# Spread stage takes a fourth hidden group ahead, with computed schedules for splitting, multiplying, loading and storing its chunks

A Trainium2 kernel in raw Bass, reviewed for correctness before it was run.

## The reference

~~~python
import math
import jax, jax.numpy as jnp
from jax import lax
import numpy as np
D_MODEL = 1024
BATCH = 1
SEQ = 512
DEPTH = 2
N_BRANCH = 4
BRANCH_WIDTH = D_MODEL // 2
POOL_WINDOWS = (2, 4, 8, 16)
POOL_GROUPS = len(POOL_WINDOWS)
POOL_GROUP_DIM = BRANCH_WIDTH // POOL_GROUPS
HGRN_HEAD_DIM = 128
HGRN_HEADS = BRANCH_WIDTH // HGRN_HEAD_DIM
HGRN_CHUNK = 64
GMLP_CHUNK = 128
GMLP_GROUPS = 4
GMLP_GROUP_DIM = BRANCH_WIDTH // GMLP_GROUPS
FOX_HEAD_DIM = 128
FOX_HEADS = BRANCH_WIDTH // FOX_HEAD_DIM
FOX_BLOCK = 128
N_IN = BRANCH_WIDTH * (1 + 4 + 2 + 3) + FOX_HEADS
PEER_HEADS = 8
PEER_N_KEYS = 128
PEER_N_EXPERTS = PEER_N_KEYS * PEER_N_KEYS
PEER_TOPK = 16
PEER_QUERY_DIM = 256
PEER_HALF = PEER_QUERY_DIM // 2
PEER_BLOCK = 128
ALPHA = (2.0 * DEPTH) ** 0.25
BETA = (8.0 * DEPTH) ** -0.25
LN_EPS = 1e-5
RMS_EPS = 1e-6
NEG_BIG = -1e30
kernel_name = "hybrid_pool_hgrn2_gmlp_fox_peer_deepnorm"
def layer_norm(x, g, b):
    xf = x.astype(jnp.float32)
    mu = jnp.mean(xf, -1, keepdims=True)
    var = jnp.mean(jnp.square(xf - mu), -1, keepdims=True)
    return ((xf - mu) * lax.rsqrt(var + LN_EPS) * g + b).astype(x.dtype)
def rms_norm(x, g):
    xf = x.astype(jnp.float32)
    return xf * lax.rsqrt(jnp.mean(jnp.square(xf), -1, keepdims=True) + RMS_EPS) * g
def pool_mixer(p, pool_w, pool_scale):
    B, S, _ = p.shape
    pf = p.astype(jnp.float32)
    cs = jnp.cumsum(pf, axis=1)
    cs = jnp.concatenate([jnp.zeros_like(cs[:, :1]), cs], axis=1)
    t1 = jnp.arange(1, S + 1, dtype=jnp.float32)[None, :, None]
    outs = []
    for g, w in enumerate(POOL_WINDOWS):
        sl = slice(g * POOL_GROUP_DIM, (g + 1) * POOL_GROUP_DIM)
        cg = cs[..., sl]
        lo = jnp.pad(cg[:, :S + 1 - w], ((0, 0), (w - 1, 0), (0, 0)))
        mean = (cg[:, 1:] - lo) / jnp.minimum(t1, float(w))
        outs.append(mean - pf[..., sl])
    d = jnp.stack(outs, axis=2).astype(p.dtype)
    y = jnp.einsum('bsgc,gcd->bsgd', d, pool_w).reshape(B, S, BRANCH_WIDTH)
    return y * pool_scale
def hgrn2_mixer(q, f_raw, i, g, lb, norm_g):
    B, S, _ = q.shape
    H, Dh, C = HGRN_HEADS, HGRN_HEAD_DIM, HGRN_CHUNK
    n = S // C
    zf = f_raw.astype(jnp.float32)
    k = (1.0 - lb) * jax.nn.sigmoid(-zf)
    log_f = jnp.log1p(-k)
    def chunks(z):
        return z.astype(jnp.float32).reshape(B, n, C, H, Dh).transpose(1, 0, 3, 2, 4)
    mask = jnp.tril(jnp.ones((C, C), bool))[None, None, :, :, None]
    def step(state, inp):
        qc, kc, vc, lc = inp
        b = jnp.cumsum(lc, axis=2)
        o_inter = jnp.einsum('bhtk,bhkv->bhtv', qc * jnp.exp(b), state)
        diff = b[:, :, :, None, :] - b[:, :, None, :, :]
        decay = jnp.exp(jnp.where(mask, diff, NEG_BIG))
        a = jnp.einsum('bhtk,bhtsk,bhsk->bhts', qc, decay, kc)
        o = o_inter + jnp.einsum('bhts,bhsv->bhtv', a, vc)
        b_last = b[:, :, -1:, :]
        new_state = jnp.exp(b_last[:, :, 0, :, None]) * state + jnp.einsum(
            'bhsk,bhsv->bhkv', kc * jnp.exp(b_last - b), vc)
        return new_state, o
    s0 = jnp.zeros((B, H, Dh, Dh), jnp.float32)
    _, o = lax.scan(step, s0, (chunks(jax.nn.silu(q.astype(jnp.float32))), chunks(k), chunks(i), chunks(log_f)))
    o = o.transpose(1, 0, 3, 2, 4).reshape(B, S, H, Dh)
    o = rms_norm(o, norm_g).reshape(B, S, BRANCH_WIDTH)
    return (o * jax.nn.silu(g.astype(jnp.float32))).astype(q.dtype)
def gmlp_mixer(u, v, ln_g, ln_b, ws, bs):
    B, S, _ = u.shape
    n = S // GMLP_CHUNK
    u = jax.nn.gelu(u)
    v = layer_norm(jax.nn.gelu(v), ln_g, ln_b)
    vc = v.reshape(B, n, GMLP_CHUNK, GMLP_GROUPS, GMLP_GROUP_DIM)
    ws_causal = ws * jnp.tril(jnp.ones((GMLP_CHUNK, GMLP_CHUNK), ws.dtype))
    s = jnp.einsum('gts,bnsgc->bntgc', ws_causal, vc) + bs.T[None, None, :, :, None]
    return u * s.reshape(B, S, BRANCH_WIDTH)
def fox_mixer(q, k, v, f_logit):
    B, S, _ = q.shape
    H, Dh, Bq = FOX_HEADS, FOX_HEAD_DIM, FOX_BLOCK
    nb = S // Bq
    c = jnp.cumsum(jax.nn.log_sigmoid(f_logit.astype(jnp.float32)), axis=1).transpose(0, 2, 1)
    qh = q.reshape(B, S, H, Dh).transpose(0, 2, 1, 3) * (Dh ** -0.5)
    kh = k.reshape(B, S, H, Dh).transpose(0, 2, 1, 3)
    vh = v.reshape(B, S, H, Dh).transpose(0, 2, 1, 3)
    qb = qh.reshape(B, H, nb, Bq, Dh).transpose(2, 0, 1, 3, 4)
    cb = c.reshape(B, H, nb, Bq).transpose(2, 0, 1, 3)
    pos_k = jnp.arange(S)
    def block(args):
        qi, ci, blk = args
        pos_q = blk * Bq + jnp.arange(Bq)
        logits = jnp.einsum('bhtd,bhsd->bhts', qi.astype(jnp.float32), kh.astype(jnp.float32))
        logits = logits + ci[..., None] - c[:, :, None, :]
        logits = jnp.where(pos_q[:, None] >= pos_k[None, :], logits, NEG_BIG)
        p = jax.nn.softmax(logits, axis=-1)
        return jnp.einsum('bhts,bhsd->bhtd', p.astype(vh.dtype), vh)
    o = lax.map(block, (qb, cb, jnp.arange(nb)))
    return o.transpose(1, 0, 3, 2, 4).reshape(B, S, BRANCH_WIDTH)
def token_mixer_block(x, w_in, b_fox_f, pool_w, pool_scale, lb, hgrn_norm_g,
                      gmlp_ln_g, gmlp_ln_b, gmlp_ws, gmlp_bs, w_gate, b_gate, w_branch, w_out):
    B, S, D = x.shape
    W = BRANCH_WIDTH
    h = jnp.einsum('bsd,dn->bsn', x, w_in)
    splits = [W * j for j in range(1, 11)]
    (p_in, hq, hf, hi, hg, gu, gv, fq, fk, fv, ff) = jnp.split(h, splits, axis=-1)
    a = pool_mixer(p_in, pool_w, pool_scale)
    b = hgrn2_mixer(hq, hf, hi, hg, lb, hgrn_norm_g)
    c = gmlp_mixer(gu, gv, gmlp_ln_g, gmlp_ln_b, gmlp_ws, gmlp_bs)
    d = fox_mixer(fq, fk, fv, ff + b_fox_f)
    br = jnp.stack([a, b, c, d], axis=2)
    gates = jax.nn.sigmoid(jnp.einsum('bsd,dn->bsn', x, w_gate) + b_gate).reshape(B, S, N_BRANCH, D)
    merged = jnp.einsum('bsmw,mwd,bsmd->bsd', br, w_branch, gates)
    return jnp.einsum('bsd,de->bse', merged, w_out)
def peer_ffn(x, wq, keys, u_tab, v_tab):
    B, S, D = x.shape
    T = B * S
    xt = x.reshape(T, D)
    q = jnp.einsum('td,dn->tn', xt, wq).reshape(T, PEER_HEADS, 2, PEER_HALF).astype(jnp.float32)
    s1 = jnp.einsum('thd,hkd->thk', q[:, :, 0], keys[0].astype(jnp.float32))
    s2 = jnp.einsum('thd,hkd->thk', q[:, :, 1], keys[1].astype(jnp.float32))
    v1, i1 = lax.top_k(s1, PEER_TOPK)
    v2, i2 = lax.top_k(s2, PEER_TOPK)
    cand = (v1[..., :, None] + v2[..., None, :]).reshape(T, PEER_HEADS, PEER_TOPK * PEER_TOPK)
    cidx = (i1[..., :, None] * PEER_N_KEYS + i2[..., None, :]).reshape(T, PEER_HEADS, PEER_TOPK * PEER_TOPK)
    top_s, pos = lax.top_k(cand, PEER_TOPK)
    eidx = jnp.take_along_axis(cidx, pos, axis=-1)
    gate = jax.nn.softmax(top_s, axis=-1).astype(x.dtype)
    nblk = T // PEER_BLOCK
    def blk(args):
        xb, eb, gb = args
        hidden = jax.nn.gelu(jnp.einsum('td,thkd->thk', xb, u_tab[eb]))
        return jnp.einsum('thk,thkd->td', gb * hidden, v_tab[eb])
    y = lax.map(blk, (xt.reshape(nblk, PEER_BLOCK, D),
                      eidx.reshape(nblk, PEER_BLOCK, PEER_HEADS, PEER_TOPK),
                      gate.reshape(nblk, PEER_BLOCK, PEER_HEADS, PEER_TOPK)))
    return y.reshape(B, S, D)
def setup_inputs(seed: int = 0) -> dict:
    key = jax.random.key(seed)
    ks = jax.random.split(key, 24)
    f32 = jnp.float32
    L, D, W = DEPTH, D_MODEL, BRANCH_WIDTH
    def nrm(k, shape, scale):
        return jax.random.normal(k, shape, f32) * scale
    return {
        "x": nrm(ks[0], (BATCH, SEQ, D), 1.0),
        "w_in": nrm(ks[1], (L, D, N_IN), D ** -0.5),
        "b_fox_f": nrm(ks[2], (L, FOX_HEADS), 0.1),
        "pool_w": nrm(ks[3], (L, POOL_GROUPS, POOL_GROUP_DIM, POOL_GROUP_DIM), POOL_GROUP_DIM ** -0.5),
        "pool_scale": 1.0 + nrm(ks[4], (L, W), 0.02),
        "hgrn_lb_logits": nrm(ks[5], (L, W), 0.1),
        "hgrn_norm_g": 1.0 + nrm(ks[6], (L, HGRN_HEAD_DIM), 0.02),
        "gmlp_ln_g": 1.0 + nrm(ks[7], (L, W), 0.02),
        "gmlp_ln_b": nrm(ks[8], (L, W), 0.02),
        "gmlp_ws": nrm(ks[9], (L, GMLP_GROUPS, GMLP_CHUNK, GMLP_CHUNK), 0.02),
        "gmlp_bs": 1.0 + nrm(ks[10], (L, GMLP_GROUPS, GMLP_CHUNK), 0.01),
        "w_gate": nrm(ks[11], (L, D, N_BRANCH * D), D ** -0.5),
        "b_gate": nrm(ks[12], (L, N_BRANCH * D), 0.02),
        "w_branch": nrm(ks[13], (L, N_BRANCH, W, D), BETA * W ** -0.5),
        "w_out": nrm(ks[14], (L, D, D), BETA * D ** -0.5),
        "ln1_g": 1.0 + nrm(ks[15], (L, D), 0.02),
        "ln1_b": nrm(ks[16], (L, D), 0.02),
        "peer_wq": nrm(ks[17], (L, D, PEER_HEADS * PEER_QUERY_DIM), D ** -0.5),
        "peer_keys": nrm(ks[18], (L, 2, PEER_HEADS, PEER_N_KEYS, PEER_HALF), PEER_HALF ** -0.5),
        "peer_u": nrm(ks[19], (L, PEER_N_EXPERTS, D), D ** -0.5),
        "peer_v": nrm(ks[20], (L, PEER_N_EXPERTS, D), BETA),
        "ln2_g": 1.0 + nrm(ks[21], (L, D), 0.02),
        "ln2_b": nrm(ks[22], (L, D), 0.02),
    }
def reference(x, w_in, b_fox_f, pool_w, pool_scale, hgrn_lb_logits, hgrn_norm_g, gmlp_ln_g, gmlp_ln_b,
              gmlp_ws, gmlp_bs, w_gate, b_gate, w_branch, w_out, ln1_g, ln1_b, peer_wq, peer_keys,
              peer_u, peer_v, ln2_g, ln2_b):
    p_lb = jax.nn.softmax(hgrn_lb_logits.astype(jnp.float32), axis=0)
    lower_bounds = jnp.cumsum(p_lb, axis=0) - p_lb[0]
    for l in range(DEPTH):
        mix = token_mixer_block(x, w_in[l], b_fox_f[l], pool_w[l], pool_scale[l], lower_bounds[l],
                                hgrn_norm_g[l], gmlp_ln_g[l], gmlp_ln_b[l], gmlp_ws[l], gmlp_bs[l],
                                w_gate[l], b_gate[l], w_branch[l], w_out[l])
        x = layer_norm(ALPHA * x + mix, ln1_g[l], ln1_b[l])
        ffn = peer_ffn(x, peer_wq[l], peer_keys[l], peer_u[l], peer_v[l])
        x = layer_norm(ALPHA * x + ffn, ln2_g[l], ln2_b[l])
    return x
_drawn_inputs = setup_inputs
def setup_inputs(seed=0):
    import zlib
    import numpy as np
    out = dict(_drawn_inputs(seed))
    spreads = {}
    factors = {'b_fox_f': 3.092,
     'pool_scale': 3.573,
     'hgrn_lb_logits': 8.0,
     'hgrn_norm_g': 4.133,
     'gmlp_ln_g': 29.332,
     'gmlp_ln_b': 29.96,
     'gmlp_bs': 14.59,
     'b_gate': 4.354}
    for name, (base, spread) in spreads.items():
        noise = np.random.default_rng([zlib.crc32(name.encode()), seed]).standard_normal(out[name].shape)
        drawn = base * np.exp(spread * noise) if base else spread * noise
        out[name] = __import__('jax').numpy.asarray(drawn.astype(out[name].dtype))
    for name, factor in factors.items():
        out[name] = (out[name] * factor).astype(out[name].dtype)
    return out
~~~

## The kernel before

This version passed the check below.

Parts that the change does not touch are left out, as marked.

~~~python
import math
from contextlib import ExitStack
import concourse.bass as bass
from concourse import mybir
F32 = mybir.dt.float32
F32R = mybir.dt.float32r
U32 = mybir.dt.uint32
U16 = mybir.dt.uint16
ALU = mybir.AluOpType
ACT = mybir.ActivationFunctionType
AX = mybir.AxisListType.X
ds = bass.ds
P = 128
D_MODEL = 1024
SEQ = 512
DEPTH = 2
KT = D_MODEL // P
NT = SEQ // P
W = D_MODEL // 2
WT = W // P
POOL_WINDOWS = (2, 4, 8, 16)
PEER_HEADS = 8
TOPK = 16
PAIRS = PEER_HEADS * TOPK
N_LISTS = 2 * PEER_HEADS
ALPHA = (2.0 * DEPTH) ** 0.25
LN_EPS = 1e-5
RMS_EPS = 1e-6
NEG_BIG = -1e30
LOWEST = -3.0e38
FOX_SCALE = float(P) ** -0.5
LEVELS = (64, 32, 16, 8)
FORGET_ROWS = (0, 32, 64, 96)
DIAG = 8
EC = 4
NG = P // EC
FAR = P
TD = SEQ - FAR
DT = TD // P
TB = 32
NTB = TD // TB
AHEAD_ROUTE = 12
AHEAD_SPREAD = 3
SPLIT_AHEAD = 2
MADE_FIRST = 2
SPLIT_FIRST = 3
NG_AHEAD = AHEAD_ROUTE + AHEAD_SPREAD
NG_FULL = NG - NG_AHEAD
GATES_EARLY = 6
GATES_AHEAD = 16
GATE0_AT = (1408, 2432)
N_EXPERTS = P * P
RING = 5
FAR_DOTS = (13,) * 8 + (12,) * 2
FAR_PER_GROUP = FAR_DOTS + (13,) * 6 + (4,) * 11 + (3,) * 2 + (0,) * 2
WIDE = 4
N_CAND = WIDE * TOPK + (TOPK - WIDE) * WIDE
T_POOL, T_HQ, T_GU, T_FQ, T_HF, T_FK = range(6)
N_HI, N_HG, N_GV, N_FV = range(4)
W_IN_ORDER = (0, 1, 5, 7, 2, 8, 3, 4, 6, 9)
def make_link(eng, sem, start=0):
    done = [0]
    def link(ins):
        done[0] += 1
        ins.then_inc(sem, 1)
        eng.wait_ge(sem, start + done[0])
    link.done = done
    return link
def as_f32(v):
    return v.bitcast(F32)
def matmul_split(nc, out, lhsT, rhs, first, last):
    (lh, ll), (rh, rl) = lhsT, rhs
    nc.tensor.matmul(out, lh, rl, start=first, stop=False)
    nc.tensor.matmul(out, lh, rh, start=False, stop=False)
    return nc.tensor.matmul(out, ll, rh, start=False, stop=last)
def matmul_high(nc, out, high, rhs, first):
    rh, rl = rhs
    nc.tensor.matmul(out, high, rl, start=first, stop=False)
    nc.tensor.matmul(out, high, rh, start=False, stop=False)
def build_program(nc, a):
    with ExitStack() as whole:
        class Signals:
            def __init__(self):
                self.named, self.held = {}, ExitStack()
            def __call__(self, name):
                if name not in self.named:
                    self.named[name] = self.held.enter_context(nc.semaphore(name))
                return self.named[name]
            def clear(self, pool):
                for signal in self.named.values():
                    pool.sem_clear(signal)
            def release(self):
                self.held.close()
        sem = Signals()
        layers_seen = {}
        def sb(ctx, name, shape, dt=F32, side="left"):
            n = layers_seen[name] = layers_seen.get(name, -1) + 1
            return ctx.enter_context(nc.sbuf_tensor(f"{name}_{n}" if n else name, shape, dt, side=side))
        bank = [whole.enter_context(nc.psum_tensor(f"bank{i}", [P, 512], F32)) for i in range(8)]
        pool_rc = sb(whole, "pool_rc", [P, WT, 16])
# ... lines 101 to 187 left out
        class Norm:
# ... lines 189 to 196 left out
            def tokens(self, t):
                return self.x_near[:, t - 1, :] if t else x_far[:]
            def normalize(self, dve, link, t, add, before=lambda half: None):
                s, V = self.s, nc.vector
                tok = self.tokens(t)
# ... lines 202 to 219 left out
            def root(self, act, t):
                act.wait_ge(self.s["var_ready"], t + 1)
                nc.scalar.activation(self.std[:, t:t + 1], self.std[:, t:t + 1], ACT.Sqrt).then_inc(self.s["std_ready"], 1)
            def turn(self, t):
                for half in range(2):
                    for q in range(4):
# ... lines 226 to 228 left out
                    tr.then_inc(self.s["turned"], 1)
            def high(self, act, t):
                for half in range(2):
                    act.wait_ge(self.s["turned"], 2 * t + half + 1)
                    nc.scalar.activation(xh[:, 4 * half:4 * half + 4, t * P:(t + 1) * P],
                                         bank[2 * t + half][:].rearrange("p (q n) -> p q n", q=4), ACT.Copy).then_inc(self.s["high_done"], 1)
            def low(self, dve, t):
                for half in range(2):
                    part = (slice(None), slice(4 * half, 4 * half + 4), slice(t * P, (t + 1) * P))
                    dve.wait_ge(self.s["high_done"], 2 * t + half + 1)
                    nc.vector.tensor_tensor(xl[part], bank[2 * t + half][:].rearrange("p (q n) -> p q n", q=4), as_f32(xh[part]),
                                            ALU.subtract).then_inc(self.s["low_done"], 1)
# ... lines 241 to 243 left out
        def enter_stage(layer, projT, projN, w_ff, ffT, peer_before, load_next, first_block, gate0_raw, gate0, signals):
            n_T, n_N = 3, 2
            n_pairs = n_T + n_N
            with ExitStack() as ctx:
# ... lines 248 to 265 left out
                with nc.Block() as block:
                    @block.sync
                    def _(sp):
                        def load(j, b):
                            for r in range(2):
                                if 2 * j + b:
                                    sp.wait_ge(w_low, 4 * j + 2 * b + r - 1)
                                sp.dma_start(raw[:, r], a["w_in"][layer, block_of(j, b)][:, 4 * r:4 * r + 4, :]).then_inc(loaded[r], 16)
                        def store(t):
                            if layer:
                                sp.wait_ge(s["x_ready"], t + 1)
# ... lines 277 to 311 left out
                    def _(pe):
                        def turn(t):
                            if layer:
                                pe.wait_ge(s["x_ready"], t + 1)
# ... lines 316 to 319 left out
                            norm.turn(t)
                        def first(t, b):
                            tok = slice(t * P, (t + 1) * P)
                            for k in range(KT):
# ... lines 324 to 362 left out
                        mm.then_inc(mm_done, 1)
                    def keep_first(eng, copy, parity, t):
                        eng.wait_ge(mm_done, 2 * t + parity + 1)
                        copy(projN[:, parity, t, :], bank[2 * t + parity][:]).then_inc(kept[parity], 1)
                    def pairs_after_first(eng, split, copy, scaled, parity):
                        def out(j, b, dst, first, copy=copy):
                            for n in range(4 * b + parity, 4 * b + 4, 2):
                                eng.wait_ge(mm_done, 8 * j + n + 1)
                                copy(dst[:, 2 * (j - first) + n // 4, n % 4, :], bank[n][:]).then_inc(kept[parity], 1)
                        if layer:
                            eng.wait_ge(s["x_out"], 16 * NT)
                        with eng.Fori(1, n_T) as j:
                            out(j, 0, projT, 1)
# ... lines 376 to 385 left out
                    def _(act):
                        def copy(o, i):
                            return nc.scalar.activation(o, i, ACT.Copy)
                        def scaled(o, i):
                            return nc.scalar.activation(o, i, ACT.Copy, scale=FOX_SCALE)
                        def high(j, b):
                            if isinstance(j, int) and j == 1:
                                act.wait_ge(mm_done, 7 + b)
# ... lines 394 to 421 left out
                    def _(dve):
# ... lines 423 to 425 left out
                        def scaled(o, i):
                            return nc.vector.tensor_scalar(o, i, FOX_SCALE, None, ALU.mult)
                        def low(j, b):
                            for r in range(2):
                                dve.wait_ge(w_high, 4 * j + 2 * b + r + 1)
# ... lines 431 to 463 left out
        def query_stage(layer, merged, early, keys, mixed, qT, load_next, raw, wo_in):
            with ExitStack() as ctx:
# ... lines 466 to 479 left out
                with nc.Block() as block:
                    @block.sync
                    def _(sp):
# ... lines 483 to 488 left out
                        sp.dma_start(norm.b_row, a["ln1_b"][layer].partition_broadcast(P)).then_inc(s["rows_in"], 16)
                        def load(n):
                            for r in range(2):
                                if n == 0:
# ... lines 493 to 495 left out
                                sp.dma_start(wq_raw[:, r], a["peer_wq"][layer, n][:, 4 * r:4 * r + 4, :]).then_inc(loaded[r], 16)
                        def store(t):
                            sp.wait_ge(s["x_ready"], t + 1)
                            sp.dma_start(a["x_mid"][:, t - 1], norm.tokens(t)).then_inc(s["x_out"], 16)
# ... lines 500 to 509 left out
                    def _(pe):
                        def first_projection():
                            for k in range(KT):
# ... lines 513 to 515 left out
                                for left, right, low in ((mh, wo_h, None), (ml, wo_h, mixed_low), (mh, wo_l, wo_low)):
                                    if low is not None:
                                        pe.wait_ge(low, k + 1)
                                    for j in range(4):
                                        t, half = j // 2, j % 2
# ... lines 521 to 524 left out
                        def out_projection(t, part):
# ... lines 526 to 530 left out
                            mm.then_inc(s["sum_ready"] if part else wo_half, 1)
                        def turn(t):
                            pe.wait_ge(s["x_ready"], t + 1)
                            norm.turn(t)
                        def half_tokens(n, part):
                            b, cols, tok = n // 4, slice(n % 4 * P, (n % 4 + 1) * P), slice(part * 2 * P, (part + 1) * 2 * P)
                            pe.wait_ge(s["low_done"], 4 * part + 4 if part else max(4, n + 1))
                            for k in range(KT):
                                if n % 4 == 0 and k % 4 == 0 and part == 0:
# ... lines 540 to 560 left out
                        for n in range(8):
# ... lines 562 to 568 left out
                            mm.then_inc(mm_done, 1)
                    def keep(eng, copy, i, b, parity):
                        for n in range(4 * b + parity, 4 * b + 4, 2):
                            eng.wait_ge(mm_done, 8 * i + n + 1)
                            copy(qT[:, 2 * i + b, n % 4, :], bank[n][:]).then_inc(kept[parity], 1)
                    @block.scalar
                    def _(act):
                        def copy(o, i):
                            return nc.scalar.activation(o, i, ACT.Copy)
                        def high(i, b):
                            if i:
                                act.wait_ge(mm_done, 4 * b + 4)
# ... lines 581 to 608 left out
                    def _(dve):
                        link = make_link(dve, s["chain"])
                        def copy(o, i):
                            return nc.vector.tensor_copy(o, i)
                        def low(i, b, parts=range(2)):
                            for r in parts:
                                dve.wait_ge(w_high, 4 * i + 2 * b + r + 1)
# ... lines 616 to 651 left out
        for layer in range(DEPTH):
            with ExitStack() as upper:
# ... lines 654 to 688 left out
                def first_u(stage, group):
                    def load(sp, r):
                        half = slice(EC // 2 * r, EC // 2 * (r + 1))
                        sp.dma_start(ur[:, half], a["peer_u"][layer, group, :, half]).then_inc(peer(f"{stage}_u_in{r}"), 16)
                    return load
                far = Far(nc, a, layer, sb, peer, upper, x_far)
# ... lines 695 to 722 left out
def merge_stage(nc, a, layer, sb, sem, bank, projT, xh, xl, spare, first_w, first_branch, merged, wo_raw, wo_in, clear_entered):
    KW = KT + WT
    with ExitStack() as ctx:
# ... lines 726 to 746 left out
        added = sem("mg_added")
        def units(eng, m, body):
            if m < 2:
                for n in range(KT):
# ... lines 751 to 758 left out
        THIRD_AT = KT + 1
# ... lines 760 to 778 left out
        with nc.Block() as block:
            @block.sync
            def _(sp):
                sp.dma_start(b_gate[:], a["b_gate"][layer]).then_inc(bias_in, 16)
                def load(n, m, dt, b):
                    sp.dma_start(raw[:, b, needed(n)], a["w_merge"][layer, m, dt, :, needed(n)]).then_inc(loaded[b], 16)
                def load_logits(n):
# ... lines 786 to 814 left out
            def _(pe):
                pe.sem_inc(br_mm, 2)
                for m in range(4):
                    if m:
                        pe.wait_ge(br_low, branches_rounded(m))
                    branch = [[high_of(m, k) for k in range(WT)], [brl[:, m % 2, k, :] for k in range(WT)]]
                    def multiply(n, dt, b):
                        if isinstance(n, int) and n == 0:
                            pe.wait_ge(w_high, 1)
# ... lines 824 to 857 left out
            def _(act):
                act.sem_inc(gated, 2)
                def split_branch(m, parts=None):
# ... lines 861 to 864 left out
                    for part in parts or [slice(0, WT)]:
                        nc.scalar.activation(brh[:, m % 2, part], projT[:, m, part], ACT.Copy).then_inc(br_high, 1)
                def high(n, b):
                    act.wait_ge(br_mm, n + 1)
                    if isinstance(n, int) and n in (GATES_AHEAD, GATES_AHEAD + 1):
# ... lines 870 to 876 left out
                for m in range(4):
                    if m in (0, 2):
                        split_branch(m + 1)
                    def sigmoids(n, dt, b, last=False):
                        here = isinstance(n, int) and n < GATES_AHEAD
                        if here:
# ... lines 883 to 900 left out
            def _(dve):
                V = nc.vector
# ... lines 903 to 905 left out
                def split_branch(m, k=None):
# ... lines 907 to 916 left out
                    for k in range(WT):
                        dve.wait_ge(br_high, k + 1)
                        V.tensor_tensor(brl[:, 0, k], projT[:, 0, k], as_f32(high_of(0, k)), ALU.subtract).then_inc(br_low, 1)
                def low(n, b):
                    dve.wait_ge(w_high, n + 1)
                    V.tensor_tensor(wl[:, b, needed(n)], raw_of(n, b), as_f32(wh[:, b, needed(n)]),
                                    ALU.subtract).then_inc(w_low, 1)
                split_branch(0)
                for m in range(4):
                    if m in (0, 2):
                        split_branch(m + 1)
                    def products(n, dt, b, last=False):
                        dve.wait_ge(gated, n + 3)
                        dve.wait_ge(br_mm, n + 3)
# ... lines 931 to 950 left out
class HiddenAhead:
    def __init__(self, nc, a, layer, ctx, sb, sem, bank, x, u, load_next, stage, first, groups, next_stage):
        self.nc, self.a, self.layer, self.bank, self.x, self.first = nc, a, layer, bank, x, first
        self.ur, self.uh, self.ul = u
# ... lines 955 to 964 left out
    def load(self, sp, n, r):
        H = EC // 2
        sp.wait_ge(self.u_low, EC * n + H * r + H)
        sp.dma_start(self.ur[:, H * r:H * r + H],
                     self.a["peer_u"][self.layer, NG_FULL + self.first + n, :, H * r:H * r + H]).then_inc(self.u_in[r], 16)
    def store(self, sp, n, r):
        H = EC // 2
        sp.wait_ge(self.h_act, EC * n + H * r + H + 4)
        sp.dma_start(self.a["hidden"][self.first + n, :, H * r:H * r + H], self.hid[:, H * r:H * r + H]).then_inc(self.h_out[r], 16)
    def load_for_next_stage(self, sp, groups, r):
        H = EC // 2
        sp.wait_ge(self.u_low, EC * groups + H * r + H)
        self.load_next(sp, r)
    def loads_and_stores(self, sp, groups):
# ... lines 979 to 987 left out
        for r in range(2):
            sp.wait_ge(self.h_out[r], 16 * groups + 16)
    def high(self, act, n, c):
        act.wait_ge(self.u_in[c // (EC // 2)], 16 * n + 16)
        act.wait_ge(self.h_mm, EC * n + c + 1)
        self.nc.scalar.activation(self.uh[:, c], self.ur[:, c], ACT.Copy).then_inc(self.u_high, 1)
    def low(self, eng, n, c):
        eng.wait_ge(self.u_high, EC * n + c + 1)
        eng.tensor_tensor(self.ul[:, c], self.ur[:, c], as_f32(self.uh[:, c]), ALU.subtract).then_inc(self.u_low, 1)
    def multiply(self, pe, n, c, part=slice(0, KT)):
        xh, xl = self.x
        if part.start == 0:
# ... lines 1000 to 1004 left out
        if part.stop == KT:
            mm.then_inc(self.h_mm, 1)
    def high_for_next(self, act, c):
        act.wait_ge(self.next_in[c // (EC // 2)], 16)
        act.wait_ge(self.h_mm, EC * self.groups + c + 1)
        self.nc.scalar.activation(self.uh[:, c], self.ur[:, c], ACT.Copy).then_inc(self.next_high, 1)
    def low_for_next(self, eng, c):
        eng.wait_ge(self.next_high, c + 1)
        eng.tensor_tensor(self.ul[:, c], self.ur[:, c], as_f32(self.uh[:, c]), ALU.subtract).then_inc(self.next_low, 1)
    def multiply_for_next(self, pe, c, part=slice(0, KT)):
        xh, xl = self.x
        if part.start == 0:
# ... lines 1017 to 1021 left out
        if part.stop == KT:
            mm.then_inc(self.next_mm, 1)
    def gelu(self, act, n, c):
        act.wait_ge(self.h_mm, EC * n + c + 5)
        act.wait_ge(self.h_out[c // (EC // 2)], 16 * n + 16)
        self.nc.scalar.activation(self.hid[:, c, :], self.bank[4 + c][:, 0:TD], ACT.Gelu_apprx_tanh).then_inc(self.h_act, 1)
class Far:
# ... lines 1029 to 1056 left out
    def weigh(self, dve):
        V = self.nc.vector
# ... lines 1059 to 1068 left out
def route_stage(nc, a, layer, sb, sem, bank, qT, keys, x, u, load_next, ident, iota_row, rowT, colT, gateT, far):
    H, K = PEER_HEADS, TOPK
    with ExitStack() as ctx:
# ... lines 1072 to 1098 left out
        LEAD = 2
        PER_TILE = EC * AHEAD_ROUTE // NT
        EXP_AT = 3 * PER_TILE // 4
        TURN_AT = PER_TILE // 2
        def chunks(step, eng, t, start, stop):
            for chunk in range(PER_TILE * t + LEAD + start, min(PER_TILE * t + LEAD + stop, EC * AHEAD_ROUTE)):
                step(eng, chunk // EC, chunk % EC)
        with nc.Block() as block:
# ... lines 1107 to 1121 left out
            def _(pe):
                def score(t):
                    for j in range(4):
# ... lines 1125 to 1129 left out
                        mm.then_inc(scored, 1)
                def turn(t, scores_kept):
                    pe.wait_ge(routed, t)
                    pe.wait_ge(sc_ready, scores_kept)
# ... lines 1134 to 1201 left out
            def _(dve):
                V = nc.vector
# ... lines 1204 to 1263 left out
                        ins = V.scalar_tensor_tensor(out=found[:, side].rearrange("p j (h k) -> p (j h) k", k=K), in0=lower, scalar=1.0,
                                                     in1=lower, op0=ALU.mult, op1=ALU.max)
                    link(ins)
                    for b in range(4):
                        half = K >> (b + 1)
                        for side in range(2):
                            mask = bit[:, b, side:side + 1, :].to_broadcast([P, half, PAIRS])
                            if b == 0:
                                ins = V.copy_predicated(found[:, side].rearrange("p j (h k) -> p j h k", k=K),
                                                        mask.rearrange("p j (h k) -> p j h k", k=K),
                                                        lists[:, side, half:].unsqueeze(3).to_broadcast([P, half, H, K]))
                            else:
                                ins = V.copy_predicated(found[:, side, 0:half], mask, found[:, side, half:2 * half])
                        link(ins)
                    if t == 0:
                        link(V.scalar_tensor_tensor(out=rankf[:, 0, :], in0=row, scalar=float(P), in1=col, op0=ALU.mult, op1=ALU.add))
                        V.tensor_scalar(far.index[:], rankf[:, 0, :], float(far.base), None, ALU.add).then_inc(far.indexed, 1)
                    dve.wait_ge(expd, t + 1)
                    link(V.tensor_reduce(total[:], gate[:], AX, ALU.add))
                    link(V.reciprocal(total[:], total[:]))
                    weights = gate[:] if t else far.gate[:].rearrange("p (h k) -> p h k", k=K)
                    link(V.tensor_tensor(weights, gate[:], total[:].unsqueeze(2).to_broadcast([P, H, K]), ALU.mult))
                    if t:
                        V.engine_nop().then_inc(routed, 1)
                dve.wait_ge(ahead.next_low, 1)
                ahead.low_for_next(nc.vector, 1)
def spread_stage(nc, a, layer, sb, sem, bank, x, u, load_next, iota_row, rowT, colT, gateT):
    STEP = 16
    with ExitStack() as ctx:
        ahead = HiddenAhead(nc, a, layer, ctx, sb, sem, bank, x, u, load_next, "sp", AHEAD_ROUTE, AHEAD_SPREAD, "ex")
        hot_row = sb(ctx, "hot_row", [P, STEP, P])
        hot_first = sb(ctx, "hot_first", [P, 2, 4, P])
        hot_col = sb(ctx, "hot_col", [P, 2, STEP, P])
        distance = sb(ctx, "distance", [P, 4, P])
        stage = sb(ctx, "stage", [P, 2, P, TB])
        rows_hot = sem("sp_rows_hot")
        rows_hot_a = sem("sp_rows_hot_a")
        cols_hot = sem("sp_cols_hot")
        chain_a = sem("sp_chain_a")
        spread = sem("sp_spread")
        kept = sem("sp_kept")
        stored = [sem(f"sp_stored{b}") for b in range(2)]
        TURNS = TB // STEP
        STEPS = NTB * TURNS
        CHUNKS = EC * AHEAD_SPREAD
        assert STEPS == 2 * CHUNKS
        def scalar_of(v, n, s):
            return v[:, n * STEP + s:n * STEP + s + 1]
        def two_ahead(step, step_for_next, eng, n, turn):
            chunk = n // 2 + 2
            if n % 2 == turn and chunk < CHUNKS:
                step(eng, chunk // EC, chunk % EC)
            elif n % 2 == turn:
                step_for_next(eng, chunk - CHUNKS)
        with nc.Block() as block:
            @block.gpsimd
            def _(pool):
                def body(n):
                    for g in range(2, 4):
                        pool.wait_ge(spread, 4 * n + g + 1)
                        for s in range(4 * g, 4 * g + 4):
                            ins = nc.gpsimd.tensor_scalar(hot_row[:, s, :], iota_row[:], scalar_of(rowT, n, s), None, ALU.is_equal)
                        ins.then_inc(rows_hot, 1)
                for n in range(STEPS):
                    body(n)
            @block.vector
            def _(dve):
                def body(n):
                    for g in range(4):
                        if n:
                            dve.wait_ge(spread, 4 * n + g - 3)
                        if g == 0:
                            for s in range(4 * g, 4 * g + 4):
                                nc.vector.tensor_scalar(hot_first[:, n % 2, s, :], iota_row[:], scalar_of(rowT, n, s), None, ALU.is_equal)
                        for s in range(4 * g, 4 * g + 4):
                            ins = nc.vector.tensor_scalar(hot_col[:, n % 2, s, :], iota_row[:], scalar_of(colT, n, s), scalar_of(gateT, n, s),
                                                          ALU.is_equal, ALU.mult)
                        ins.then_inc(cols_hot, 1)
                        if g == 1:
                            two_ahead(ahead.low, ahead.low_for_next, dve, n, 1)
                dve.sem_inc(cols_hot, 4)
                dve.sem_inc(ahead.u_low, 4)
                for n in range(STEPS):
                    body(n)
                ahead.low_for_next(dve, SPLIT_FIRST - 1)
            @block.tensor
            def _(pe):
                def body(n):
                    for g in range(4):
                        pe.wait_ge(kept, 4 * n + g + 1)
                        if g == 1:
                            pe.wait_ge(rows_hot_a, n + 1)
                        if g >= 2:
                            pe.wait_ge(rows_hot, 2 * n + g - 1)
                        pe.wait_ge(cols_hot, 4 * n + g + 5)
                        for s in range(4):
                            rows = hot_row[:, 4 * g + s, :] if g else hot_first[:, n % 2, s, :]
                            mm = nc.tensor.matmul(bank[g][:, s * P:(s + 1) * P], rows, hot_col[:, n % 2, 4 * g + s, :],
                                                  start=True, stop=True)
                        mm.then_inc(spread, 1)
                        if g == 1 and n >= 2:
                            part = slice(n % 2 * KT // 2, (n % 2 + 1) * KT // 2)
                            chunk = n // 2 + 1
                            if chunk < CHUNKS:
                                ahead.multiply(pe, chunk // EC, chunk % EC, part)
                            else:
                                ahead.multiply_for_next(pe, 0, part)
                pe.sem_inc(spread, 4)
                pe.sem_inc(ahead.h_mm, 4)
                ahead.multiply(pe, 0, 1)
                for n in range(STEPS):
                    body(n)
                ahead.multiply_for_next(pe, 1)
            @block.scalar
            def _(act):
                def one_hot_rows(n):
                    act.wait_ge(spread, 4 * n + 2)
                    for s in range(4):
                        ins = nc.scalar.activation(distance[:, s, :], iota_row[:], ACT.Abs, scale=-1.0, bias=scalar_of(rowT, n, 4 + s))
                    ins.then_inc(chain_a, 1)
                    act.wait_ge(chain_a, n + 1)
                    nc.scalar.activation(hot_row[:, 4:8, :], distance[:], ACT.Relu, scale=-1.0, bias=1.0).then_inc(rows_hot_a, 1)
                def body(n):
                    b, q = n // TURNS % 2, n % TURNS
                    two_ahead(ahead.high, ahead.high_for_next, act, n, 0)
                    act.wait_ge(stored[b], 16 * (n // TURNS // 2) + 16)
                    for g in range(4):
                        act.wait_ge(spread, 4 * n + g + 5)
                        nc.scalar.activation(stage[:, b, :, q * STEP + 4 * g:q * STEP + 4 * g + 4],
                                             bank[g][:].rearrange("p (t c) -> p c t", t=4), ACT.Copy).then_inc(kept, 1)
                        if g == 1 and n + 1 < STEPS:
                            one_hot_rows(n + 1)
                        made = n // 2 + 1 if n % 2 and n > 1 else n if n < 2 else CHUNKS
                        if g == 2 and made < CHUNKS:
                            ahead.gelu(act, made // EC, made % EC)
                act.sem_inc(kept, 4)
                act.sem_inc(stored[0], 16)
                act.sem_inc(stored[1], 16)
                act.sem_inc(ahead.h_act, 4)
                one_hot_rows(0)
                for n in range(STEPS):
                    body(n)
                ahead.high_for_next(act, SPLIT_FIRST - 1)
            @block.sync
            def _(sp):
                for r in range(2):
                    sp.sem_inc(ahead.h_out[r], 16)
                for n in range(NTB):
                    group, b = n // EC, n % 2
                    if group + 1 < AHEAD_SPREAD and n % EC < 2:
                        ahead.load(sp, group + 1, n % EC)
                    if n == NTB - 4:
                        ahead.load_for_next_stage(sp, AHEAD_SPREAD, 0)
                    if n == NTB - 2:
                        ahead.load_for_next_stage(sp, AHEAD_SPREAD, 1)
                    if n % 2:
                        ahead.store(sp, group, n % EC // 2)
                    sp.wait_ge(kept, 4 * TURNS * (n + 1) + 4)
                    sp.dma_start(a["gates"][:, :, n], stage[:, b].rearrange("p (g c) t -> p g c t", c=EC)).then_inc(stored[b], 16)
    return [(stored[b], 16 * (NTB // 2) + 16) for b in range(2)], [(ahead.h_out[b], 16 * AHEAD_SPREAD + 16) for b in range(2)]
def experts_stage(nc, a, layer, sb, sem, bank, xh, xl, u, far, storing, projected, closing_norm, first_block, pj):
    V, A = nc.vector, nc.scalar.activation
    H = EC // 2
    with ExitStack() as ctx:
        ur, uh, ul = u
        wh = sb(ctx, "w_high", [P, 2, EC, TD], F32R)
        hid = sb(ctx, "hid", [P, 2, EC, TD])
        G = sb(ctx, "G", [P, NTB, EC, TB])
        vr = sb(ctx, "v_raw", [P, EC, D_MODEL])
        vh = sb(ctx, "v_high", [P, EC, D_MODEL], F32R)
        vl = sb(ctx, "v_low", [P, EC, D_MODEL], F32R)
        wl = sb(ctx, "w_low", [P, 2, EC, TD], F32R)
        u_in = [sem(f"ex_u_in{r}") for r in range(2)]
        v_in = [sem(f"ex_v_in{r}") for r in range(2)]
        G_in = sem("ex_G_in")
        hid_in = [sem(f"ex_hid_in{b}") for b in range(2)]
        u_high = sem("ex_u_high")
        u_low = sem("ex_u_low")
        v_high = sem("ex_v_high")
        v_low = sem("ex_v_low")
        h_mm = sem("ex_h_mm")
        h_act = sem("ex_h_act")
        gates_stored, hidden_stored = storing
        w_mul = sem("ex_w_mul")
        w_high = sem("ex_w_high")
        w_low = sem("ex_w_low")
        y_mm = sem("ex_y_mm")
        y_done = sem("ex_y_done")
        x_in = sem("ex_x_in")
        far_done = sem("ex_far_done")
        chain = sem("ex_chain")
        closes = layer == DEPTH - 1
        norm = closing_norm(ctx)
        s = norm.s
        next_raw = first_block[0].rearrange("p (r k n) -> p r k n", r=2, n=512)
        next_high, next_low = (v.rearrange("p (k n) -> p k n", n=512) for v in first_block[1:])
        def cols(r):
            return slice(r * 512, (r + 1) * 512)
        def groups(eng, start, stop, body):
            with eng.Fori(0, (stop - start) // 2) as i:
                for b in range(2):
                    body(start + 2 * i + b, (start + b) % 2)
            if (stop - start) % 2:
                body(stop - 1, (stop - 1) % 2)
        with nc.Block() as block:
# ... lines 1469 to 1546 left out
            def _(pe):
                pe.sem_inc(h_mm, 4)
                pe.sem_inc(y_mm, 4)
                def hidden(n, start=0):
                    for c in range(start, EC):
# ... lines 1552 to 1557 left out
                        mm.then_inc(h_mm, 1)
                def output(n, b, first=False, last=False):
                    pe.wait_ge(w_low, EC * n + EC + 4)
                    for r in range(2):
# ... lines 1562 to 1594 left out
            def _(act):
                act.sem_inc(h_act, 4)
                def split_u(n, c):
                    act.wait_ge(u_in[c // H], 16 * n + 16)
                    act.wait_ge(h_mm, EC * n + c + 1)
                    A(uh[:, c], ur[:, c], ACT.Copy).then_inc(u_high, 1)
                def gelu(n, b, c):
                    act.wait_ge(h_mm, EC * n + c + 5)
                    if not isinstance(n, int) or n >= 2:
# ... lines 1604 to 1670 left out
            def _(dve):
# ... lines 1672 to 1739 left out
                if closes:
                    dve.wait_ge(x_in, 16)
                    for t in range(1, NT):
                        norm.normalize(dve, link, t, add=True,
                                       before=lambda half: dve.wait_ge(y_done, 2 * (t - 1) + half + 1))
                else:
                    norm.low(dve, 0)
# ... lines 1747 to 1750 left out
def mixer_stage(nc, a, layer, sb, sem, merging, gate0, bank, x, spare, projT, projN, ffT, ident, ident_r, lvl_mask, neg_mask, head_sel,
                pool_rc, scan_keep, one_minus_lb, minus_rest, fmax, fsum):
    V = nc.vector
    NL = len(LEVELS)
    with ExitStack() as ctx:
# ... lines 1756 to 1808 left out
        UNITS = WT * NT
# ... lines 1810 to 1815 left out
        first_step[("end", 0)] = range(at, UNITS + 4)
        def fox_steps(step, part):
            for s in first_step[part]:
                step(s)
# ... lines 1820 to 1868 left out
        with nc.Block() as block:
# ... lines 1870 to 1907 left out
            def _(pe):
                def logits(n):
# ... lines 1910 to 1918 left out
                    nc.tensor.matmul(b[:, t * P:cols], ident_r[:], neg_mask[:], start=False, stop=True).then_inc(fx_mm, 1)
                def turn(n):
                    pe.wait_ge(fx_p, n + 1)
                    if n:
# ... lines 1923 to 2046 left out
            def _(act):
                A = nc.scalar.activation
# ... lines 2049 to 2353 left out
def kernel(**inputs):
# ... lines 2355 to 2357 left out
    L = DEPTH
# ... lines 2359 to 2388 left out
    a = {n: nc.dram_tensor(f"{n}_dram", x.shape, mybir.dt.from_np(x.dtype), kind="ExternalInput").ap() for n, x in arrays.items()}
    a["gates"] = nc.dram_tensor("gates_scratch", (P, NG, NTB, EC, TB), F32, kind="Internal").ap()
    a["gate_logits"] = nc.dram_tensor("gate_logits_scratch", (GATES_AHEAD, P, SEQ), F32, kind="Internal").ap()
    a["hidden"] = nc.dram_tensor("hidden_scratch", (NG_AHEAD, P, EC, TD), F32, kind="Internal").ap()
    a["x_res"] = nc.dram_tensor("x_res_scratch", (P, NT, D_MODEL), F32, kind="Internal").ap()
    a["x_mid"] = nc.dram_tensor("x_mid_scratch", (P, DT, D_MODEL), F32, kind="Internal").ap()
    a["out"] = nc.dram_tensor("out_dram", (1, SEQ, D_MODEL), F32, kind="ExternalOutput").ap()
# ... lines 2396 to 2399 left out
~~~

## The change

The change moves one more expert group out of the experts stage, so the spread stage makes four groups of hidden activations (16 chunks) in its 24 steps. The old fixed rhythm of one chunk per two steps no longer fits, so the 120 matmul units are dealt evenly over steps 2 to 23. From that deal, tables give the step at which each chunk is rounded, split, multiplied, passed through gelu, loaded and stored. The far-token work per group is redistributed to keep the same total with one fewer full group.

~~~diff
--- before.py
+++ after.py
@@ -39,9 +39,9 @@
 DT = TD // P
 TB = 32
 NTB = TD // TB
 AHEAD_ROUTE = 12
-AHEAD_SPREAD = 3
+AHEAD_SPREAD = 4
 SPLIT_AHEAD = 2
 MADE_FIRST = 2
 SPLIT_FIRST = 3
 NG_AHEAD = AHEAD_ROUTE + AHEAD_SPREAD
@@ -51,9 +51,9 @@
 GATE0_AT = (1408, 2432)
 N_EXPERTS = P * P
 RING = 5
 FAR_DOTS = (13,) * 8 + (12,) * 2
-FAR_PER_GROUP = FAR_DOTS + (13,) * 6 + (4,) * 11 + (3,) * 2 + (0,) * 2
+FAR_PER_GROUP = FAR_DOTS + (13,) * 5 + (5,) * 7 + (4,) * 7 + (0,) * 2
 WIDE = 4
 N_CAND = WIDE * TOPK + (TOPK - WIDE) * WIDE
 T_POOL, T_HQ, T_GU, T_FQ, T_HF, T_FK = range(6)
 N_HI, N_HG, N_GV, N_FV = range(4)
@@ -1305,16 +1305,36 @@
         stored = [sem(f"sp_stored{b}") for b in range(2)]
         TURNS = TB // STEP
         STEPS = NTB * TURNS
         CHUNKS = EC * AHEAD_SPREAD
-        assert STEPS == 2 * CHUNKS
+        UNITS = KT * (CHUNKS - 1)
+        def units_of(n):
+            first, last = (KT * 2 + UNITS * m // (STEPS - 2) for m in (max(n - 2, 0), max(n - 1, 0)))
+            return [(c, slice(max(first - KT * c, 0), min(last - KT * c, KT))) for c in range(first // KT, (last - 1) // KT + 1)
+                    if first < last]
+        begun, made = {}, {0: 0, 1: 1}
+        for n in range(STEPS):
+            for c, part in units_of(n):
+                if part.start == 0:
+                    begun[c] = n
+                if part.stop == KT:
+                    made[c] = n
+        begun[CHUNKS + 1] = STEPS
+        high_at = {begun[c] - 2: c for c in begun}
+        low_at = {begun[c] - 1: c for c in begun}
+        gelu_at = {made[c]: c for c in made if c < CHUNKS}
+        load_at, store_at = {0: (1, 0)}, {}
+        for c in range(3, CHUNKS, 2):
+            load_at[(begun[c] - 1) // 2] = ((c + 1) // EC, c % EC // 2) if c % EC == 1 else (c // EC + 1, 1)
+        for c in range(1, CHUNKS, 2):
+            store_at.setdefault(max(made[c] // 2, 1), []).append((c // EC, c % EC // 2))
+        assert len(high_at) == len(low_at) == CHUNKS and len(gelu_at) == CHUNKS and len(load_at) == CHUNKS // 2
         def scalar_of(v, n, s):
             return v[:, n * STEP + s:n * STEP + s + 1]
-        def two_ahead(step, step_for_next, eng, n, turn):
-            chunk = n // 2 + 2
-            if n % 2 == turn and chunk < CHUNKS:
+        def two_ahead(step, step_for_next, eng, chunk):
+            if chunk is not None and chunk < CHUNKS:
                 step(eng, chunk // EC, chunk % EC)
-            elif n % 2 == turn:
+            elif chunk is not None:
                 step_for_next(eng, chunk - CHUNKS)
         with nc.Block() as block:
             @block.gpsimd
             def _(pool):
@@ -1339,9 +1359,9 @@
                             ins = nc.vector.tensor_scalar(hot_col[:, n % 2, s, :], iota_row[:], scalar_of(colT, n, s), scalar_of(gateT, n, s),
                                                           ALU.is_equal, ALU.mult)
                         ins.then_inc(cols_hot, 1)
                         if g == 1:
-                            two_ahead(ahead.low, ahead.low_for_next, dve, n, 1)
+                            two_ahead(ahead.low, ahead.low_for_next, dve, low_at.get(n))
                 dve.sem_inc(cols_hot, 4)
                 dve.sem_inc(ahead.u_low, 4)
                 for n in range(STEPS):
                     body(n)
@@ -1360,15 +1380,14 @@
                             rows = hot_row[:, 4 * g + s, :] if g else hot_first[:, n % 2, s, :]
                             mm = nc.tensor.matmul(bank[g][:, s * P:(s + 1) * P], rows, hot_col[:, n % 2, 4 * g + s, :],
                                                   start=True, stop=True)
                         mm.then_inc(spread, 1)
-                        if g == 1 and n >= 2:
-                            part = slice(n % 2 * KT // 2, (n % 2 + 1) * KT // 2)
-                            chunk = n // 2 + 1
-                            if chunk < CHUNKS:
-                                ahead.multiply(pe, chunk // EC, chunk % EC, part)
-                            else:
-                                ahead.multiply_for_next(pe, 0, part)
+                        if g == 1:
+                            for chunk, part in units_of(n):
+                                if chunk < CHUNKS:
+                                    ahead.multiply(pe, chunk // EC, chunk % EC, part)
+                                else:
+                                    ahead.multiply_for_next(pe, 0, part)
                 pe.sem_inc(spread, 4)
                 pe.sem_inc(ahead.h_mm, 4)
                 ahead.multiply(pe, 0, 1)
                 for n in range(STEPS):
@@ -1384,19 +1403,18 @@
                     act.wait_ge(chain_a, n + 1)
                     nc.scalar.activation(hot_row[:, 4:8, :], distance[:], ACT.Relu, scale=-1.0, bias=1.0).then_inc(rows_hot_a, 1)
                 def body(n):
                     b, q = n // TURNS % 2, n % TURNS
-                    two_ahead(ahead.high, ahead.high_for_next, act, n, 0)
+                    two_ahead(ahead.high, ahead.high_for_next, act, high_at.get(n))
                     act.wait_ge(stored[b], 16 * (n // TURNS // 2) + 16)
                     for g in range(4):
                         act.wait_ge(spread, 4 * n + g + 5)
                         nc.scalar.activation(stage[:, b, :, q * STEP + 4 * g:q * STEP + 4 * g + 4],
                                              bank[g][:].rearrange("p (t c) -> p c t", t=4), ACT.Copy).then_inc(kept, 1)
                         if g == 1 and n + 1 < STEPS:
                             one_hot_rows(n + 1)
-                        made = n // 2 + 1 if n % 2 and n > 1 else n if n < 2 else CHUNKS
-                        if g == 2 and made < CHUNKS:
-                            ahead.gelu(act, made // EC, made % EC)
+                        if g == 2 and n in gelu_at:
+                            ahead.gelu(act, gelu_at[n] // EC, gelu_at[n] % EC)
                 act.sem_inc(kept, 4)
                 act.sem_inc(stored[0], 16)
                 act.sem_inc(stored[1], 16)
                 act.sem_inc(ahead.h_act, 4)
@@ -1408,17 +1426,17 @@
             def _(sp):
                 for r in range(2):
                     sp.sem_inc(ahead.h_out[r], 16)
                 for n in range(NTB):
-                    group, b = n // EC, n % 2
-                    if group + 1 < AHEAD_SPREAD and n % EC < 2:
-                        ahead.load(sp, group + 1, n % EC)
-                    if n == NTB - 4:
-                        ahead.load_for_next_stage(sp, AHEAD_SPREAD, 0)
-                    if n == NTB - 2:
-                        ahead.load_for_next_stage(sp, AHEAD_SPREAD, 1)
-                    if n % 2:
-                        ahead.store(sp, group, n % EC // 2)
+                    b = n % 2
+                    if n in load_at:
+                        group, r = load_at[n]
+                        if group < AHEAD_SPREAD:
+                            ahead.load(sp, group, r)
+                        else:
+                            ahead.load_for_next_stage(sp, AHEAD_SPREAD, r)
+                    for group, half in store_at.get(n, ()):
+                        ahead.store(sp, group, half)
                     sp.wait_ge(kept, 4 * TURNS * (n + 1) + 4)
                     sp.dma_start(a["gates"][:, :, n], stage[:, b].rearrange("p (g c) t -> p g c t", c=EC)).then_inc(stored[b], 16)
     return [(stored[b], 16 * (NTB // 2) + 16) for b in range(2)], [(ahead.h_out[b], 16 * AHEAD_SPREAD + 16) for b in range(2)]
 def experts_stage(nc, a, layer, sb, sem, bank, xh, xl, u, far, storing, projected, closing_norm, first_block, pj):
~~~

## The check

The check is the build for the chip, then a run in the instruction-level simulator with its race detector on. The run must end, and the outputs must be finite and agree with the reference within bounds. The ways it can end:

A. it passes
B. a data race: two accesses to the same memory (SBUF, PSUM or DRAM) that nothing orders, a PSUM bank conflict among them
C. a semaphore race: a wait that different increments can meet, or an increment or clear that is not ordered with a wait and can change what the wait sees
D. deadlock or hang: instructions wait on each other for ever, whether the build finds the cycle, the simulator stops, or the run times out
E. NaN or inf turns up in an output or on the way
F. wrong values: finite, but they differ from the reference by more than the check allows
G. a read of memory that was never written or still holds another tile's data, or an access out of bounds
H. the build refuses the kernel: no space, an operand or instruction that the hardware rules do not allow, or a check of the builder such as low-precision accumulation
I. the chip stops the program with an error

## The review, before the run

**Unit deal.** `STEPS` = 24, `CHUNKS` = 16, `UNITS` = 120. `units_of(n)` covers units 16 to 136, which are chunks 2 to 16, with no gap or overlap. Chunk 16 is `multiply_for_next(pe, 0, part)`. The results are:
- `begun` for chunks 2..17: 2, 3, 5, 6, 8, 9, 10, 12, 13, 15, 16, 18, 19, 21, 22, 24.
- `made` for chunks 0..15: 0, 1, 3, 4, 6, 7, 9, 10, 12, 13, 15, 16, 18, 19, 21, 22.

All keys of `high_at`, `low_at` and `gelu_at` are distinct, so the asserts on those lengths hold.

**High, low and multiply order.** Each chunk is rounded two steps and split one step before it begins. `high` needs chunk c-4 multiplied: chunk 8 at step 8 needs chunk 4, made at step 6. Safe.

**Stores of `hid`.** `store_at` gives (0,0) at 1, (0,1) at 2, (1,0) at 3, (1,1) at 5, (2,0) at 6, (2,1) at 8, (3,0) at 9 and (3,1) at 11. Each `h_act` wait is met by a gelu within the same two steps or earlier. From group 1 on, each `h_out` wait in `gelu` names an earlier store. Safe.

**Far dots.** The old and new `FAR_PER_GROUP` both have 31 entries and sum to 256. How the experts stage slices them with `NG_FULL` = 16 is in lines not shown. `hidden_scratch` grows with `NG_AHEAD`, so group index 15 is in range.

**Loads of `ur`: the place that deserves the least trust.** `load(n, r)` waits `EC * n + H * r + H` on `u_low`. That is the point at which half r of group n-1 has been split. After chunk 5 (group 1, half 0) the right load is therefore (2,0). The table says `((c + 1) // EC, c % EC // 2) if c % EC == 1`:
- c = 5 gives 6 // 4 = 1, so (1,0).
- c = 9 gives (2,0).
- c = 13 gives (3,0).

The complete table is {0:(1,0), 1:(1,1), 2:(1,0), 4:(2,1), 5:(2,0), 7:(3,1), 8:(3,0), 10:(4,1)}. It has 8 entries, so `len(load_at) == CHUNKS // 2` passes. Half 1 is right. Half 0 is one group behind, (1,0) is loaded twice, and (4,0) is absent.

Consequences in time order:
1. At SP trip 2 the second (1,0) waits only for `u_low` >= 6. That was already satisfied for the first load at trip 0, so this wait protects nothing new. The only other order is trip 1's `kept` >= 20, which is the end of ACT step 3.
2. The DMA then rewrites `ur[:, 0:2]`. ACT step 4 runs `high` of chunk 5 on `ur[:, 1]`. DVE steps 4 and 5 run `low` of chunks 4 and 5 on both slots. ACT's wait of `u_in[0]` >= 32 was met by the first load, and neither `high` of chunk 5 nor `low` of chunks 4 and 5 waits for the second. A DMA write and engine reads of the same SBUF bytes are unordered. The bytes being equal does not order them.
3. The second load raises `u_in[0]` to 48, so `high` of chunk 8 at step 8 passes on group 1's data. The real (2,0) is issued only after step 9, and races with `high` of chunk 9 at step 10. The values of groups 2 and 3 in half 0 would be wrong.
4. `load_for_next_stage(sp, AHEAD_SPREAD, 0)` never runs. At ACT step 20, `high_for_next` for chunk 0 waits `next_in[0]` >= 16 for ever. `kept` then stops and SP hangs in trip 10.

The race is in step 4 of layer 0, well before the missing load stops ACT in step 20. With the race detector on, the race should be reported first. A hang is the outcome if the detector reports only after a completed run, or if the build checks for unreachable waits. The doubled increments on `u_in[0]` could also be reported as a semaphore fault, but that is less likely. The first load is already known complete, because `high` of chunk 4 waits for it before `kept` reaches 20.

**Other buffers.** The one-hot tiles, `stage`, `stored` and banks 0 to 3 keep their old protocol.

Chances: A 1%, B 60%, C 7%, D 26%, E 0.5%, F 2%, G 0.5%, H 2.5%, I 0.5%.

Forecast: B

## The result

The version failed with a data race.

~~~text
RaceCondition: Single-core race (core 0)
WRITE(merged) without proper synchronization with prior op READ(merged) which is DVE instruction #1145, but this WRITE is only synchronized with DVE instructions through #1132. The current op is SDMA packets on HWDGE queue of SP (qSPDynamicHW) engines 0,1,2,3,4,5,6,7,8,9,10,11,12,13,14,15 (#190 on engine 0).
Prior Instruction I-8259 : DVE TensorTensor wait:S[sp_u_high]>=5 out=[dt.float32r@u_low_set:[[4096, 128], [1, 1024]]] in=[dt.float32@merged_set:[[4096, 128], [1, 1024]], dt.float32@u_high_set:[[4096, 128], [1, 1024]]] op=AluOpType.subtract  update:S[sp_u_low]++1
Current Instruction I-10352 :  SP DMACopy wait:S[sp_u_low]>=6 out=[dt.float32@merged_set:[[4096, 128], [1, 2048]]] in=[dt.float32@peer_u_dram_set+15204352:[[4096, 128], [1, 2048]]] queue=qSPDynamicHW mode=Copy oob_is_err=True cce_op=AluOpType.bypass single_packet=False ant_dge_precooked=True  update:S[sp_u_in0]+=16
~~~

## The repair

A later version passed the same check. Against the failing version:

~~~diff
--- before.py
+++ after.py
@@ -1318,19 +1318,19 @@
                     begun[c] = n
                 if part.stop == KT:
                     made[c] = n
         begun[CHUNKS + 1] = STEPS
         high_at = {begun[c] - 2: c for c in begun}
         low_at = {begun[c] - 1: c for c in begun}
         gelu_at = {made[c]: c for c in made if c < CHUNKS}
         load_at, store_at = {0: (1, 0)}, {}
         for c in range(3, CHUNKS, 2):
-            load_at[(begun[c] - 1) // 2] = ((c + 1) // EC, c % EC // 2) if c % EC == 1 else (c // EC + 1, 1)
+            load_at[(begun[c] - 1) // 2] = (c // EC + 1, c % EC // 2)
         for c in range(1, CHUNKS, 2):
             store_at.setdefault(max(made[c] // 2, 1), []).append((c // EC, c % EC // 2))
         assert len(high_at) == len(low_at) == CHUNKS and len(gelu_at) == CHUNKS and len(load_at) == CHUNKS // 2
         def scalar_of(v, n, s):
             return v[:, n * STEP + s:n * STEP + s + 1]
         def two_ahead(step, step_for_next, eng, chunk):
             if chunk is not None and chunk < CHUNKS:
                 step(eng, chunk // EC, chunk % EC)
             elif chunk is not None:
~~~

## Why

The fault is one line in the new table of loads:

`load_at[(begun[c] - 1) // 2] = ((c + 1) // EC, c % EC // 2) if c % EC == 1 else (c // EC + 1, 1)`

An odd chunk c closes one half of group `c // EC`. The load that may follow refills that half for the next group, `c // EC + 1`. With `EC` = 4, the first branch gives (5 + 1) // 4 = 1 for c = 5, 2 for c = 9 and 3 for c = 13. The right values are 2, 3 and 4. Half 0 therefore lags one group: (1,0) is issued at SP trips 0 and 2, and (4,0) never.

The tool's message matches this in three ways.

- **The DMA.** `load` waits for `EC * n + H * r + H`, which is 6 for (1,0), and the message shows `S[sp_u_low]>=6` and `S[sp_u_in0]+=16`. One group of `peer_u` holds 128 × 4 × 1024 = 524288 elements. Read as an element offset, 15204352 is group 29, which is `NG_FULL` + `AHEAD_ROUTE` + 1 = 16 + 12 + 1 in layer 0.
- **The reader.** `low` waits for `EC * n + c + 1`, so `S[sp_u_high]>=5` is chunk 4, group 1's first. That chunk was rounded only after the first (1,0) had landed, so the DMA in the message is the second one.
- **The gap.** Before trip 2, SP last passed trip 1's wait, `kept` >= 20, which is the end of ACT step 3 and covers DVE step 3. In DVE step 4, group 0 issues 4 + 4 tensor instructions, group 1 issues 4, and then comes `low` of chunk 4. That is the 13th, and 1132 + 13 = 1145. The count takes waits as unnumbered.

The threshold of 6 had already been needed for the first load. It says that chunks 0 and 1 were split, and nothing about chunks 4 and 5, which now occupy `ur[:, 0:2]`. The buffer is reported as `merged`, which shows that `ur` lies in that tensor's memory.

The repair changes only that line, to `(c // EC + 1, c % EC // 2)`. At trip 2 the load becomes (2,0), and its wait becomes 4 × 2 + 2 = 10. That count is reached when `low` of chunk 5 is done. `low` itself waits for `high`, so both readers of the half have finished. This cures the fault: the order now exists, and the right data is fetched.

The half-1 entries come out the same as before: (1,1), (2,1), (3,1), (4,1). The same line also restores (4,0), which goes through `load_for_next_stage`. The assert on `len(load_at)` held in both versions, because it counts entries and does not compare them.

Two later consequences of the bad table were not run, since the detector stopped first:

- `high` of chunk 8 at ACT step 8 would pass on the extra increment and round group 1's data.
- `high_for_next` at ACT step 20 would wait on `next_in[0]`, for which no shown line of this stage issues a load.

The counting of chunks 0 and 1 in `sp_u_low` rests partly on lines left out, but it fits the threshold of 6 in the message, with the 4 that `dve.sem_inc(ahead.u_low, 4)` adds.

## On a chip

Yes, by the code. The reported overwrite carries the same bytes, but half 0 of groups 2 and 3 would be rounded from stale or half-replaced data, and the wait for the next stage's first half would probably never be met (not run). The Trainium skill's page "DMA: Bandwidth & Descriptors" says the completion semaphore is the ordering a kernel author has for DMAs, and `high` of chunks 8 and 9 waits for 48 on `u_in[0]`, a count that the repeated load meets without (2,0).

## The review in hindsight

The forecast was right, and the cause and place were the ones the tool reported. The deciding step was to write out the whole of `load_at` and hold each entry against the meaning of the wait in `load`. That showed "(1,0) is loaded twice, and (4,0) is absent", although `len(load_at) == CHUNKS // 2` passes.

The second step that mattered was to ask what the repeated wait protects: "That was already satisfied for the first load at trip 0". From there it took trip 1's `kept` >= 20 as the only other order and named `low` of chunk 4 in DVE step 4 as a reader left exposed. That is the instruction in the message.

The review also put the race ahead of the missing load, by step 4 against step 20, which separated B from D. The hang and the stale values it describes remain not run.

## What to carry to other kernels

When a fixed schedule is replaced by computed tables, write out every entry and check that each buffer half is loaded exactly once per group, in order. An assert on the number of entries passes while one is doubled and another is missing. A threshold wait protects a reuse only if reaching its count means that the readers of the data being replaced are done, so a load issued twice with the same threshold gets no order from that wait against the second set of readers.
